# A change to a kernel

A Trainium2 kernel in Tile. Each change is traced through the code before it is run; then its result is given, and at the end why.

## The inputs

From the reference program:

~~~python
D_MODEL = 1024
BATCH = 1
SEQ = 1024
DEPTH = 1
EPS = 1e-6
POOL_WINDOWS = (2, 4, 8, 16)
N_POOL_GROUPS = len(POOL_WINDOWS)
POOL_WIDTH = D_MODEL // 2
POOL_GC = POOL_WIDTH // N_POOL_GROUPS
HEAD_DIM = 64
N_Q_HEADS = (D_MODEL // 2) // HEAD_DIM
N_KV_HEADS = 2
GROUP = N_Q_HEADS // N_KV_HEADS
ATTN_WIDTH = N_Q_HEADS * HEAD_DIM
KV_WIDTH = N_KV_HEADS * HEAD_DIM
WINDOW = 128
BLOCK = 128
NEG_INF = -1e30
ROPE_THETA = 500000.0
ROT_DIM = HEAD_DIM // 4
N_BRANCHES = 2
GATE_WIDTH = N_BRANCHES * D_MODEL
IN_SPLITS = (POOL_WIDTH, POOL_WIDTH + ATTN_WIDTH, POOL_WIDTH + ATTN_WIDTH + KV_WIDTH,
             POOL_WIDTH + ATTN_WIDTH + 2 * KV_WIDTH)
IN_WIDTH = POOL_WIDTH + ATTN_WIDTH + 2 * KV_WIDTH + GATE_WIDTH
D_FF = 4 * D_MODEL
kernel_name = "hybrid_pool_swa_sink_gated_block"
_drawn_inputs = setup_inputs
def setup_inputs(seed: int = 0) -> dict:
    key = jax.random.key(seed)
    ks = jax.random.split(key, 16)
    nrm = jax.random.normal
    f32 = jnp.float32
    def gain(k):
        return 1.0 + 0.1 * nrm(k, (DEPTH, D_MODEL), f32)
    return {
        "x": nrm(ks[0], (BATCH, SEQ, D_MODEL), f32),
        "g_mix_pre": gain(ks[1]),
        "w_in": nrm(ks[2], (DEPTH, D_MODEL, IN_WIDTH), f32) * D_MODEL ** -0.5,
        "b_in": 0.02 * nrm(ks[3], (DEPTH, IN_WIDTH), f32),
        "w_pool": nrm(ks[4], (DEPTH, N_POOL_GROUPS, POOL_GC, POOL_GC), f32) * POOL_GC ** -0.5,
        "pool_scale": 1.0 + 0.1 * nrm(ks[5], (DEPTH, POOL_WIDTH), f32),
        "attn_sinks": 0.5 * nrm(ks[6], (DEPTH, N_Q_HEADS), f32),
        "w_branch_pool": nrm(ks[7], (DEPTH, POOL_WIDTH, D_MODEL), f32) * POOL_WIDTH ** -0.5,
        "w_branch_attn": nrm(ks[8], (DEPTH, ATTN_WIDTH, D_MODEL), f32) * ATTN_WIDTH ** -0.5,
        "w_out": nrm(ks[9], (DEPTH, D_MODEL, D_MODEL), f32) * D_MODEL ** -0.5,
        "g_mix_post": gain(ks[10]),
        "g_mlp_pre": gain(ks[11]),
        "w_up": nrm(ks[12], (DEPTH, D_MODEL, D_FF), f32) * D_MODEL ** -0.5,
        "w_down": nrm(ks[13], (DEPTH, D_FF, D_MODEL), f32) * D_FF ** -0.5,
        "g_mlp_post": gain(ks[14]),
    }
def setup_inputs(seed=0):
    import zlib
    import numpy as np
    out = dict(_drawn_inputs(seed))
    spreads = {}
    factors = {'b_in': 3.3, 'attn_sinks': 8.0}
    for name, (base, spread) in spreads.items():
        noise = np.random.default_rng([zlib.crc32(name.encode()), seed]).standard_normal(out[name].shape)
        drawn = base * np.exp(spread * noise) if base else spread * noise
        out[name] = __import__('jax').numpy.asarray(drawn.astype(out[name].dtype))
    for name, factor in factors.items():
        out[name] = (out[name] * factor).astype(out[name].dtype)
    return out
~~~

## The kernel

This version passes the check below. Parts that the changes do not touch are left out, as marked.

~~~python
import numpy as np
from contextlib import ExitStack
import concourse.bass as bass
import concourse.tile as tile
from concourse import mybir
from concourse._compat import with_exitstack
F32 = mybir.dt.float32
F32R = mybir.dt.float32r
AF = mybir.ActivationFunctionType
ALU = mybir.AluOpType
AX = mybir.AxisListType
P = 128
S = 1024
D = 1024
NT = S // P
NK = D // P
EPS = 1e-6
NEG = -1e30
WINDOWS = (2, 4, 8, 16)
NH = 8
HD = 64
ROT = 16
THETA = 500000.0
F = 4096
NF = F // P
HEAD_ORDER = (0, 4, 1, 5, 2, 6, 3, 7)
PASSES = ((0, 0), (0, 1), (1, 0))
C_ID = 0
C_MASK = C_ID + P
C_COS = C_MASK + 2 * P
C_SIN = C_COS + NT * 8
C_CNT = C_SIN + NT * 8
C_N = C_CNT + 16
V_G = 0
V_BU = V_G + 8
V_BG = V_BU + 4
V_PS = V_BG + 16
V_ONE = V_PS + 4
V_N = V_ONE + 1
@with_exitstack
def block_kernel(ctx: ExitStack, tc, xt, x, consts, vecs, sinks, b_qkv, g_post, g_mlp, g_mlp_post,
# ... lines 42 to 44 left out
    cp = ctx.enter_context(tc.tile_pool(name="cp", bufs=1))
    bcp = ctx.enter_context(tc.tile_pool(name="bcp", bufs=2))
    st = ctx.enter_context(tc.tile_pool(name="st", bufs=3))
    wp = ctx.enter_context(tc.tile_pool(name="wp", bufs=6))
    sp = ctx.enter_context(tc.tile_pool(name="sp", bufs=3))
    psa_pool = tc.tile_pool(name="psa", bufs=1, space=bass.MemoryType.PSUM)
# ... lines 51 to 53 left out
    def nm(s):
        cnt[0] += 1
        return f"{s}_{cnt[0]}"
    def stage(shape):
        return st.tile([P] + shape, F32, tag="st", name=nm("st"))
    def wslot(shape):
        return wp.tile([P] + shape, F32R, tag="wh", name=nm("wh"))
    yp_pool = tc.tile_pool(name="yy", bufs=4, side="right")
    yy = yp_pool.__enter__()
    ga_ = ctx.enter_context(tc.tile_pool(name="ga", bufs=6))
    ap_pool = tc.tile_pool(name="ap", bufs=1)
    ap_ = ap_pool.__enter__()
    def at(tag, bufs, shape, dt=F32):
        return ap_.tile([P] + shape, dt, tag=tag, name=nm(tag), bufs=bufs)
    def bank(tag, shape=None):
        return psum["pool"].tile([P] + (shape or [512]), F32, tag=tag, name=nm(tag), bufs=psum["bufs"][tag])
    def small(n=8, tag="sm"):
        return sp.tile([P, n], F32, tag=tag, name=nm(tag))
    def flat(t):
        return t.rearrange("p a b -> p (a b)")
    def f32(ap):
        return ap.bitcast(F32)
    def split(hi, lo, src, eng=dve, first=None):
        if first is None:
            act.copy(hi, src)
        else:
            first.tensor_copy(hi, src)
        eng.tensor_tensor(lo, src, f32(hi), ALU.subtract)
    def rsqrt(out_r, sums, n):
# ... lines 83 to 96 left out
    ROOT_D = D ** -0.5
# ... lines 98 to 116 left out
    cst = cp.tile([P, C_N], F32, name="cst")
    vec = cp.tile([P, V_N], F32, name="vec")
    snk = cp.tile([P, NH], F32, name="snk")
    nsnk = cp.tile([P, NH], F32, name="nsnk")
    r1 = cp.tile([P, NT], F32, name="r1")
    eps = cp.tile([P, 1], F32, name="eps")
    dve.memset(eps, EPS)
    pad = sp.tile([P, 32], F32, name="pad", bufs=1)
# ... lines 125 to 127 left out
    ident = cst[:, C_ID:C_ID + P]
    from_prev = cst[:, C_MASK:C_MASK + P].bitcast(mybir.dt.uint32)
    own_t = cst[:, C_MASK + P:C_MASK + 2 * P]
    neg = pad[:, :1]
    def bcast(src, n):
        t = bcp.tile([P, 1024], F32, tag="bc", name=nm("bc"))
        nc.sync.dma_start(t[:, :n], src.unsqueeze(0).broadcast_to([P, n]))
        return t
    xpool = tc.tile_pool(name="xp", bufs=16, side="right", reuse_waits="tile")
    xp = xpool.__enter__()
    xs_ = []
    wq, wkv = [], []
    nc.sync.dma_start(vec, vecs)
    def mm_q(n, k, bq):
        for j, (xh, h) in enumerate(PASSES):
            pe.matmul(bq, xs_[k][n // 4][:, xh, n % 4 * P:(n % 4 + 1) * P], wq[k][:, h, :],
                      start=k == 0 and j == 0, stop=k == NK - 1 and j == 2)
    def bkv_of(n):
        return bkv[n // 2 * 2][:, n % 2, :] if n < 4 else bkv[n][:, 0, :]
    def mm_kv(n, k, joint=False):
        for j, (xh, h) in enumerate(PASSES):
            pe.matmul(bkv_of(n), xs_[k][n // 4][:, xh, n % 4 * P:(n % 4 + 1) * P],
                      wkv[k // 2][:, h, k % 2, :], start=k == 0 and j == 0 and not (joint and n % 2),
                      stop=k == NK - 1 and j == 2 and not (joint and n % 2 == 0))
    bq01 = bank("sc", [2, 512])
    bq = {0: bq01[:, 0, :], 1: bq01[:, 1, :], 2: bank("mm"), 3: bank("mm")}
    bkv = {0: bank("at", [2, 256]), 2: bank("at", [2, 256])}
    bss = bank("at", [NT])
    sq = at("qkv", 3, [S])
    ones = vec[:, V_ONE:V_ONE + 1]
    for k in range(NK):
# ... lines 159 to 167 left out
        halves_ = [xp.tile([P, 2, 512], F32R, tag="x", name=nm("x")) for _ in range(2)]
        gk = vec[:, V_G + k:V_G + k + 1]
        q = wslot([2, 512]) if k < 6 else ga_.tile([P, 2, 512], F32R, tag="ga", name=nm("wq"))
        if k % 2 == 0:
            wkv.append(ga_.tile([P, 2, 2, 256], F32R, tag="ga", name=nm("wkv")))
# ... lines 173 to 182 left out
        else:
            act.activation(xs, xs, AF.Square)
            (pool if k < NK - 1 else dve).tensor_tensor(sq, sq, xs, ALU.add)
        xs_.append(halves_)
        wq.append(q)
# ... lines 188 to 203 left out
    for th in range(2):
        for kh in range(2):
            y[th][kh] = yy.tile([P, 2, 512], F32, tag="y", name=nm("y"))
    qts = {}
    tfs = {}
    def pre_qkv(n):
# ... lines 210 to 219 left out
        b = sp.tile([P, 10, 2, 8], F32, tag="rb", name=nm("rb"), bufs=1)
# ... lines 221 to 226 left out
    def split_v(src, tag, bufs):
        t = at(tag, bufs, [2, 3, HD], F32R)
        pool.memset(f32(t[:, :, 1, :]), 0.0)
        split(t[:, 0, ::2, :], t[:, 1, ::2, :], src, pool, pool)
        return t.rearrange("p l a d -> p l (a d)")
    def post_qkv(n):
        tf = tfs.pop(n)
        t = tf[:, :768].rearrange("p (h d) -> p h d", d=HD)
        if n:
            bt, bk = bank("at"), bank("at")
        else:
            b = bank("sc", [2, 512])
            bt, bk = b[:, 0], b[:, 1]
        for m in range(4):
# ... lines 241 to 256 left out
    SCALE = HD ** -0.5
    def wide(ap):
        return ap.unsqueeze(1).unsqueeze(1).broadcast_to([P, 2, 2, P])
    def score(n, g):
# ... lines 261 to 265 left out
        s4 = scores[n][:, :, 2 * g:2 * g + 2, :]
        sb = bank("sc", [2, 2, 256])
        for i in range(2):
            m = 2 * g + i
# ... lines 270 to 277 left out
    def score_prev(n, g):
        s4, other = prev.pop((n, g))
        dve.copy_predicated(s4, wide(from_prev), other)
    def softmax_max(n):
        s8 = scores[n].rearrange("p a b k -> p (a b) k")
        nmx, es, den = (sp.tile([P, NH], F32, tag=t, name=nm(t)) for t in ("nmx", "es", "den"))
        dve.tensor_reduce(nmx, s8, AX.X, ALU.max)
        dve.scalar_tensor_tensor(nmx, nmx, -SCALE, nsnk, ALU.mult, ALU.min)
        dve.tensor_tensor(es, snk, nmx, ALU.add)
        soft[n] = s8, nmx, es, den
    def softmax_exp(n, heads):
        s8, nmx, es, den = soft[n]
        if heads[0] == 0:
            act.activation(es, es, AF.Exp)
        for h in heads:
            act.activation(s8[:, h], s8[:, h], AF.Exp, scale=SCALE, bias=nmx[:, h:h + 1], accum_out=den[:, h:h + 1])
    def softmax_scale(n):
        s8, nmx, es, den = soft.pop(n)
        dve.tensor_tensor(den, den, es, ALU.add)
        dve.reciprocal(den, den)
        dve.tensor_tensor(s8, s8, den.unsqueeze(2).broadcast_to([P, NH, P]), ALU.mult)
    probs = {}
    def attend_t(n):
        s8 = scores.pop(n)
        pt = [at("s4", 4, [NH, P], F32R) for _ in range(2)]
        for kv in range(2):
            b = bank("at", [4, P])
            for m in range(4):
                pe.transpose(b[:, m], s8[:, kv, m], ident)
            split(*(t[:, 4 * kv:4 * kv + 4] for t in pt), b)
        probs[n] = pt, None
    def attend_own(n):
        if n:
            pt = probs[n][0]
            pc = [at("s4", 4, [NH, P], F32R) for _ in range(2)]
            for t, s in zip(pc, pt):
                dve.tensor_tensor(t, f32(s), own_t.unsqueeze(1).broadcast_to([P, NH, P]), ALU.mult)
            probs[n] = pt, pc
    def attend_v(n):
        pt, pc = probs.pop(n)
        yb = bank("at", [4, P])
        mms = [(v, p, kv, j) for v, p in (((vs[n - 1], pt), (dvs[n], pc)) if n else ((vs[0], pt),))
               for j in ((0, 0), (1, 0), (0, 1)) for kv in range(2)]
        for j, (v, p, kv, (vh, ph)) in enumerate(mms):
            pe.matmul(yb.rearrange("p m q -> p (m q)"), v[:, vh, kv * HD:kv * HD + P],
                      p[ph][:, 4 * kv:4 * kv + 4].rearrange("p i q -> p (i q)"), start=j == 0, stop=j == len(mms) - 1)
        c = (n % 4) * P
        for g in range(2):
            act.copy(y[n // 4][g][:, :, c:c + P], yb[:, 2 * g:2 * g + 2])
    rb = bcp.tile([P, 1024], F32, tag="bc", name="rb_all")
    def make_rb():
        for th in range(2):
            b = bank("mm")
            for i in range(4):
                n = 4 * th + i
                pe.transpose(b[:, i * P:(i + 1) * P], r1[:, n:n + 1].broadcast_to([P, P]), ident)
            act.copy(rb[:, th * 512:(th + 1) * 512], b)
    def load_w(src, shape):
        ws = stage(shape)
        nc.sync.dma_start(ws, src)
        hi, lo = wslot(shape), wslot(shape)
        split(hi, lo, ws)
        return hi, lo
    def mm_fm(bs, whi, wlo, rhs, nk):
        for k in range(nk):
            for th in range(2):
                for hl in range(2):
                    pe.matmul(bs[th], whi[:, k, :], rhs(k, hl, th), start=k == 0 and hl == 0, stop=False)
            for th in range(2):
                pe.matmul(bs[th], wlo[:, k, :], rhs(k, 0, th), start=False, stop=k == nk - 1)
    def xr(k, hl, th):
        return xs_[k][th][:, hl, :]
    OPERAND = {1: "B11", 2: "B21", 3: "B22", 4: "T4", 5: "T1", 6: "T2", 7: "T3"}
    class Pairs:
        def __init__(self, src, big, result, close_first, close0, close1):
            self.src, self.big, self.result = src, big, result
            self.close_first, self.close0, self.close1 = close_first, close0, close1
            self.X = {n: [None] * 4 for n in OPERAND.values()}
            self.raw, self.w, self.sums, self.f0, self.b1 = {}, {}, {}, {}, {}
        def load(self, f, t=None):
            t = stage([NK, P]) if t is None else t
            nc.sync.dma_start(t, self.src[f])
            self.raw[f] = t
        def operand(self, p, i):
            r0, r1_ = self.raw[2 * p], self.raw.get(2 * p + 1)
            if i in (5, 6, 3):
                if p not in self.sums:
                    self.sums[p] = ga_.tile([P, 2, 4, P], F32, tag="ga", name=nm("ws"))
                    dve.tensor_tensor(self.sums[p][:, 0], r1_[:, :4], r1_[:, 4:], ALU.add)
                src, s2 = self.sums[p][:, 0], self.sums[p][:, 1]
                if i == 6:
                    dve.tensor_tensor(s2, src, r0[:, :4], ALU.subtract)
                    src = s2
                elif i == 3:
                    src = r0[:, 4:]
                    dve.tensor_tensor(src, src, s2, ALU.subtract)
            elif i == 7:
                src = r0[:, :4]
                dve.tensor_tensor(src, r0[:, :4], r1_[:, :4], ALU.subtract)
            else:
                src = r0[:, :4] if i == 1 else r0[:, 4:] if i == 2 else r1_[:, 4:]
            t = self.big([2, 4, P]) if i in (5, 6, 7) and p else wslot([2, 4, P])
            split(t[:, 0], t[:, 1], src)
            self.w[p, i] = t
        def prepare(self, p):
            self.load(2 * p)
            self.operand(p, 1)
            self.operand(p, 2)
        def mm(self, b, p, i, kts=range(4), after=False):
            w, xo = self.w[p, i], self.X[OPERAND[i]]
            for kt in kts:
                for j, (wh, xh) in enumerate(PASSES):
                    pe.matmul(b, w[:, wh, kt, :], xo[kt][:, xh, :], start=not after and kt == 0 and j == 0,
                              stop=kt == 3 and j == 2, skip_group_check=after)
        def m1(self, p, b, f=None):
            self.b1[p] = b
            self.mm(b, p, 1)
            self.f0[p] = self.result() if f is None else f
            act.copy(self.f0[p][:, 512:], b)
        def m2(self, p):
            b = self.b1.pop(p)
            self.mm(b, p, 2, after=True)
            self.close_first(self.f0[p][:, :512], b)
        def rest(self, p, f1, b6, b7, b5, done=(), then=None, b4=None):
            f0 = self.f0.pop(p)
            u2 = f0[:, 512:]
            if 6 not in done:
                self.mm(b6, p, 6)
            dve.tensor_tensor(u2, u2, b6, ALU.add)
            if p in self.b1:
                self.f0[p] = f0
                self.m2(p)
            if 7 not in done:
                self.mm(b7, p, 7)
            v7 = f1[:, 512:] if b4 is None else f1[:, :512]
            dve.tensor_tensor(v7, u2, b7, ALU.add)
            if then:
                then()
            self.mm(b5, p, 5)
            dve.tensor_tensor(f1[:, 512:], v7, b5, ALU.add)
            if b4 is None:
                self.mm(b7, p, 4, after=True)
                dve.tensor_tensor(f1[:, :512], u2, b7, ALU.add)
            else:
                self.mm(b4, p, 4)
                dve.tensor_tensor(v7, v7, b4, ALU.add)
            self.close1(2 * p + 1, f1)
            self.mm(b5, p, 3, after=True)
            dve.tensor_tensor(u2, u2, b5, ALU.add)
            self.close0(2 * p, f0)
    wu, wb = {}, {}
    late, between = [], ([], [])
    def flush(todo):
        while todo:
            todo.pop(0)()
    def ar(shape):
        return ga_.tile([P] + shape, F32R, tag="ga", name=nm("ar"))
    def load_u(gi):
        ws = stage([NK, P])
        nc.sync.dma_start(ws, w_u[gi])
        def parts():
            wu[gi] = wslot([NK, P]), wslot([NK, P])
            split(*wu[gi], ws)
        between[1].append(parts)
    def load_wb(gi):
        ws = stage([D])
        nc.sync.dma_start(ws, w_bp[gi])
        def parts():
            hi, lo = wb[gi] = wslot([D]), wslot([D])
            sc = vec[:, V_PS + gi:V_PS + gi + 1]
            act.activation(hi, ws, AF.Identity, scale=sc)
            dve.scalar_tensor_tensor(lo, ws, sc, f32(hi), ALU.mult, ALU.subtract)
        between[0].append(parts)
    def u_half(gi, th):
        if th == 0:
            ut[gi] = ga_.tile([P, S], F32, tag="ga", name=nm("u"))
        (whi, wlo), u = wu[gi], ut[gi]
        sl = slice(th * 512, (th + 1) * 512)
        b = bank("mm")
        mms = [(k, xh, 0) for k in range(NK) for xh in range(2)] + [(k, 0, 1) for k in range(NK)]
        for j, (k, xh, h) in enumerate(mms):
            pe.matmul(b, (whi, wlo)[h][:, k, :], xr(k, xh, th), start=j == 0, stop=j == len(mms) - 1)
            if j == 7:
                flush(between[th])
            if j % 2:
                yield 2 * 0.227
        dve.tensor_tensor(u[:, sl], b, rb[:, sl], ALU.mult)
        if th == 1 and gi < 2:
            nc.sync.dma_start(u_dram[gi], u)
        elif th == 1:
            us[gi] = u
    def wb_half(gi, dj):
        if dj == 0:
            wt[gi] = ga_.tile([P, D], F32, tag="ga", name=nm("wt"))
        (whi, wlo), t = wb[gi], wt[gi]
        sl = slice(dj * 512, (dj + 1) * 512)
        b = bank("mm")
        for j, (ph, w) in enumerate(((0, whi), (1, whi), (0, wlo))):
            pe.matmul(b, wpts[0][:, ph, gi, :], w[:, sl], start=j == 0, stop=j == 2)
        yield 3 * 0.227
        def out():
            act.copy(t[:, sl], b)
            if dj == 1:
                nc.sync.dma_start(wbp_dram[:, :, gi, :].rearrange("m c n -> c m n"),
                                  t.rearrange("c (m n) -> c m n", n=P))
        between[dj].append(out)
    us, ut, wt, wpts = {}, {}, {}, []
    def others():
        for n in range(4, NT):
            flush(late)
            bq[n] = bank("mm")
            for k in range(NK):
                mm_q(n, k, bq[n])
                yield 3 * 0.227
            if n == NT - 1:
                load_u(3)
                flush(between[1])
            bkv[n] = bank("at" if n == 4 else "mm", [1, 256])
            for k in range(NK):
                mm_kv(n, k)
                yield 3 * 0.12
            if n == 4:
                late.append(lambda: pre_qkv(4))
            else:
                pre_qkv(n)
        wps = stage([4, P])
        nc.sync.dma_start(wps, w_pool)
        between[0].append(lambda: split(wpt[:, 0], wpt[:, 1], wps))
        wpt = bcp.tile([P, 2, 4, P], F32R, tag="bc", name="wpt")
        wpts.append(wpt)
        for gi in (3, 2, 1, 0):
            load_wb(gi)
            if gi:
                load_u(gi - 1)
            yield from u_half(gi, 0)
            if gi < 3:
                yield from wb_half(gi + 1, 1)
            yield from u_half(gi, 1)
            yield from wb_half(gi, 0)
        yield from wb_half(0, 1)
    stream = others()
    owed = [0.0]
    def fill(t):
        owed[0] += t
        while owed[0] > 0:
            c = next(stream, None)
            if c is None:
                owed[0] = 0.0
                return
            owed[0] -= c
    def pool_in(gi, u, place):
        w = WINDOWS[gi]
        act.activation(u, u, AF.Identity, bias=vec[:, V_BU + gi:V_BU + gi + 1])
        src, step = u, 1
        while step < w:
            t = place()
            dve.tensor_tensor(t[:, step:], src[:, step:], src[:, :S - step], ALU.add)
            dve.tensor_copy(t[:, :step], src[:, :step])
            src, step = t, 2 * step
            yield
        dve.scalar_tensor_tensor(u[:, w - 1:], src[:, w - 1:], 1.0 / w, u[:, w - 1:], ALU.mult, ALU.subtract)
        dve.tensor_tensor(src[:, :w - 1], src[:, :w - 1], cst[:, C_CNT:C_CNT + w - 1], ALU.mult)
        dve.tensor_tensor(u[:, :w - 1], src[:, :w - 1], u[:, :w - 1], ALU.subtract)
        yield
    def y_place():
        return flat(yy.tile([P, 2, 512], F32, tag="y", name=nm("t")))
    def gate_first(f, b):
        dve.tensor_tensor(f, b, rb[:, :512], ALU.mult)
    def gate_close(m, f):
        act.activation(f, f, AF.Sigmoid, bias=vec[:, V_BG + m:V_BG + m + 1])
        nc.scalar.dma_start(z_dram[m], f)
    def gate_close0(m, f):
        dve.tensor_tensor(f[:, 512:], f[:, 512:], rb[:, 512:], ALU.mult)
        gate_close(m, f)
    def gate_close1(m, f):
        dve.tensor_tensor(f, f, rb, ALU.mult)
        gate_close(m, f)
    def gate_result():
        return flat(yy.tile([P, 2, 512], F32, tag="y", name=nm("z")))
    gt = Pairs(w_g, ar, gate_result, gate_first, gate_close0, gate_close1)
    raw_x = {}
    def load_x(kt, place):
        for k in (kt, 4 + kt):
            t = place()
            nc.sync.dma_start(t, xt[k])
            raw_x.setdefault(kt, []).append(t)
    def build_gate(kt, place):
        ab = raw_x.pop(kt)
        act.activation(ab[0], ab[0], AF.Identity, scale=vec[:, V_G + kt:V_G + kt + 1])
        gb = vec[:, V_G + 4 + kt:V_G + 5 + kt]
        a0, a1, b0, b1 = (t[:, th * 512:(th + 1) * 512] for t in ab for th in range(2))
        dve.tensor_tensor(a0, a1, a0, ALU.subtract)
        dve.scalar_tensor_tensor(a1, b1, gb, a1, ALU.mult, ALU.subtract)
        dve.scalar_tensor_tensor(b1, b1, gb, a0, ALU.mult, ALU.subtract)
        dve.scalar_tensor_tensor(b0, b0, gb, b1, ALU.mult, ALU.subtract)
        for name, src in (("T2", b1), ("T1", a0), ("T3", a1), ("T4", b0)):
            t = place()
            split(t[:, 0, :], t[:, 1, :], src)
            gt.X[name][kt] = t
    for kt in range(4):
        for n, (k, th) in (("B11", (kt, 0)), ("B21", (4 + kt, 0)), ("B22", (4 + kt, 1))):
            gt.X[n][kt] = xs_[k][th]
    LOW, HIGH = range(4), range(4, 8)
    with tc.manual_schedule(engines={mybir.EngineType.PE, mybir.EngineType.DVE, mybir.EngineType.Activation}):
        pre_qkv(0)
        pre_qkv(1)
        fill(5.4)
        post_qkv(0)
        pre_qkv(2)
        fill(2.8)
        score(0, 0)
        score_prev(0, 0)
        pre_qkv(3)
        score(0, 1)
        score_prev(0, 1)
        post_qkv(1)
        softmax_max(0)
        make_rb()
        softmax_exp(0, range(3))
        fill(3.0)
        score(1, 0)
        score_prev(1, 0)
        softmax_exp(0, range(3, 8))
        post_qkv(2)
        fill(0.7)
        score(1, 1)
        softmax_scale(0)
        score_prev(1, 1)
        softmax_max(1)
        fill(3.7)
        sums = {}
        def pump(k, gi):
            if gi not in sums:
                sums[gi] = pool_in(gi, us[gi], y_place)
            for _ in range(k):
                next(sums[gi])
        for n in range(NT):
            attend_t(n)
            if n == 0:
                softmax_exp(1, LOW)
            if n + 2 < NT:
                score(n + 2, 0)
            if n + 1 < NT:
                softmax_exp(n + 1, HIGH)
            if n + 2 < NT:
                score_prev(n + 2, 0)
            attend_own(n)
            if n + 1 < NT:
                softmax_scale(n + 1)
            flush(late)
            if n in (4, 5):
                pump(1, 3)
            elif n == 6:
                pump(1, 2)
            fill(3.8)
            if n + 2 < NT:
                score(n + 2, 1)
                score_prev(n + 2, 1)
                softmax_max(n + 2)
            if n + 3 < NT:
                post_qkv(n + 3)
            if n + 2 < NT:
                softmax_exp(n + 2, LOW)
            if n == 4:
                pump(1, 3)
            elif n == 5:
                pump(2, 3)
                nc.sync.dma_start(u_dram[3], us.pop(3))
            elif n == 6:
                pump(2, 2)
                load_x(0, lambda: at("qkv", 3, [S]))
            elif n == 7:
                pump(1, 2)
                nc.sync.dma_start(u_dram[2], us.pop(2))
                gt.prepare(0)
            fill(3.0 if n == NT - 1 else 4.4)
            attend_v(n)
            if n % 4 == 3:
                for kh in range(2):
                    nc.sync.dma_start(y_dram[n // 4 * 2 + kh], flat(y[n // 4][kh]))
        gt.prepare(1)
        fill(1e3)
        flush(between[0])
        flush(between[1])
        gt.prepare(2)
        build_gate(0, lambda: xp.tile([P, 2, 512], F32R, tag="x", name=nm("T")))
    ap_pool.__exit__(None, None, None)
    psa_pool.__exit__(None, None, None)
    psum["pool"] = ctx.enter_context(tc.tile_pool(name="ps", bufs=4, space=bass.MemoryType.PSUM,
                                                reuse_waits="tile"))
    psum["bufs"] = {"at": 4, "mm": 4}
    gp_pool = tc.tile_pool(name="gp", bufs=17, reuse_waits="tile")
    gp = gp_pool.__enter__()
    def g32(shape):
        return gp.tile([P] + shape, F32, tag="g", name=nm("g"))
    def gr(shape):
        return gp.tile([P] + shape, F32R, tag="g", name=nm("gr"))
    NG0, NHELD = 8, 5
    def first(p):
        gt.m1(p, bank("mm"), g32([S]) if 2 <= p < NHELD else None)
    def second(p):
        gt.m2(p)
        if p >= NHELD:
            nc.scalar.dma_start(z_dram[2 * p], gt.f0.pop(p))
    with tc.manual_schedule(engines={mybir.EngineType.PE}):
        first(0)
        first(1)
        first(2)
        second(0)
        gt.prepare(3)
        load_x(1, lambda: g32([S]))
        build_gate(1, lambda: gr([2, 512]))
        first(3)
        second(1)
        gt.prepare(4)
        first(4)
        second(2)
        gt.prepare(5)
        load_x(2, lambda: g32([S]))
        build_gate(2, lambda: gr([2, 512]))
        first(5)
        second(3)
        gt.prepare(6)
        first(6)
        second(4)
        load_x(3, lambda: ga_.tile([P, S], F32, tag="ga", name=nm("xr")))
        build_gate(3, lambda: gr([2, 512]))
        gt.prepare(7)
        first(7)
        second(5)
        second(6)
        second(7)
    asp = [[None, None], [None, None]]
    def load_attn():
        for kh in range(2):
            for th in range(2):
                ws = stage([2, 512])
                nc.sync.dma_start(flat(ws), y_dram[2 * th + kh])
                hi = xp.tile([P, 2, 512], F32R, tag="x", name=nm("yahi"))
                lo = xp.tile([P, 2, 512], F32R, tag="x", name=nm("yalo"))
                split(hi, lo, ws)
                asp[th][kh] = (hi, lo)
    for p in range(8):
        if NHELD <= p + 1 < 8:
            gt.f0[p + 1] = gate_result()
            nc.sync.dma_start(gt.f0[p + 1], z_dram[2 * p + 2])
        gt.load(2 * p)
        gt.load(2 * p + 1, g32([NK, P]) if p > 2 else None)
        for i in (6, 7, 5, 4, 3) if p < NG0 else (1, 6, 2, 7, 5, 4, 3):
            gt.operand(p, i)
        tag = "at" if p % 2 == 0 else "mm"
        if p >= NG0:
            gt.m1(p, bank(tag))
        gt.rest(p, gate_result(), bank(tag), bank(tag), bank(tag), then=load_attn if p == 7 else None)
    def gate_load(m):
        t = g32([S])
        nc.sync.dma_start(t, z_dram[m])
        return t
    def branch(w, rhs, z):
        whi, wlo = load_w(w, [4, P])
        bs = [bank("mm"), bank("mm")]
        mm_fm(bs, whi, wlo, rhs, 4)
        for th in range(2):
            sl = slice(th * 512, (th + 1) * 512)
            dve.tensor_tensor(z[:, sl], z[:, sl], bs[th], ALU.mult)
        return z
    def pool_part(gi):
        u = yy.tile([P, S], F32, tag="y", name=nm("d"))
        nc.sync.dma_start(u, u_dram[gi])
        if gi < 2:
            for _ in pool_in(gi, u, y_place):
                pass
        hi = xp.tile([P, S], F32R, tag="x", name=nm("yphi"))
        lo = xp.tile([P, S], F32R, tag="x", name=nm("yplo"))
        split(hi, lo, u)
        ysp[gi] = hi, lo
    ysp, za = {}, []
    for m in range(8):
        za.append(branch(w_ba[m], lambda k, hl, th: asp[th][k // 2][hl][:, k % 2, :], gate_load(8 + m)))
        if m in (2, 3, 5, 6):
            pool_part({2: 1, 3: 0, 5: 2, 6: 3}[m])
    mg = []
    def merge(m, zp):
        mt = []
        for th in range(2):
            sl = slice(th * 512, (th + 1) * 512)
            (pool if m < 6 else dve).tensor_tensor(zp[:, sl], zp[:, sl], za[m][:, sl], ALU.add)
            t = ar([2, 512]) if th == 1 and 1 <= m <= 6 else gr([2, 512])
            split(t[:, 0, :], t[:, 1, :], zp[:, sl])
            mt.append(t)
        mg.append(mt)
    wos = []
    def load_wo(k, tile_):
        s_ = stage([D])
        nc.sync.dma_start(s_, w_o[k])
        hi, lo = tile_("wohi"), tile_("wolo")
        split(hi, lo, s_)
        wos.append((hi, lo))
    def wo_early(name):
        return yy.tile([P, D], F32R, tag="y", name=nm(name))
    for m in range(8):
        if m in (4, 6):
            load_wo(m // 2 - 2, wo_early)
        zp = branch(wbp_dram[m], lambda k, hl, th: ysp[k][hl][:, th * 512:(th + 1) * 512], gate_load(m))
        if m < 7:
            merge(m, zp)
    xpool.__exit__(None, None, None)
    xqpool = tc.tile_pool(name="xq", bufs=4, side="right", reuse_waits="tile")
    xq = xqpool.__enter__()
    opool = tc.tile_pool(name="wo", bufs=12, side="right", reuse_waits="tile")
    wo = opool.__enter__()
    for k in range(2, NK):
        if k == 3:
            merge(7, zp)
            gpost_b = bcast(g_post, D)
            gmlp_b = bcast(g_mlp, D)
        load_wo(k, lambda name: wo.tile([P, D], F32R, tag="wo", name=nm(name)))
    def mean_sq(src_halves, junk_halves):
        a = small(2, "sq")
        for i in range(2):
            act.activation(junk_halves[i], src_halves[i], AF.Square, scale=ROOT_D, accum_out=a[:, i:i + 1])
        b = small()[:, :1]
        dve.tensor_scalar(b, a[:, 0:1], EPS, None, ALU.add)
        r = small(1, "rr")
        rsqrt_sum(r, a[:, 1:2], b)
        return r
    def halves(t):
        return t[:, :512], t[:, 512:]
    hs = [None] * NT
    obs = {}
    def out_mm(n, ks):
        th, i = n // 4, n % 4
        if n not in obs:
            tag = "at" if n in (0,) else "mm"
            obs[n] = bank(tag), bank(tag)
        for k in ks:
            for hl in range(2):
                l = mg[k][th][:, hl, i * P:(i + 1) * P]
                for whl in range(2 - hl):
                    for dj in range(2):
                        pe.matmul(obs[n][dj], l, wos[k][whl][:, dj * 512:(dj + 1) * 512],
                                  start=k == 0 and hl == 0 and whl == 0, stop=k == NK - 1 and hl == 1)
    def out_post(n):
        bs = obs.pop(n)
        xs = stage([D])
        nc.sync.dma_start(xs, x[n])
        t = xq.tile([P, D], F32, tag="x1", name=nm("x1"))
        r = mean_sq(bs, halves(t))
        for dj in range(2):
            sl = slice(dj * 512, (dj + 1) * 512)
            dve.scalar_tensor_tensor(t[:, sl], bs[dj], r, gpost_b[:, sl], ALU.mult, ALU.mult)
        dve.tensor_tensor(t, t, xs, ALU.add)
        nc.sync.dma_start(x1_dram[n], t)
        hs[n] = t, xs
    def out_norm(n):
        t, xs = hs[n]
        r = mean_sq(halves(t), halves(xs))
        dve.scalar_tensor_tensor(t, t, r, gmlp_b, ALU.mult, ALU.mult)
        hs[n] = t
    raw = [None] * 4
    def tr_block(th, k):
        b = bank("at", [4, P])
        for i in range(4):
            pe.transpose(b[:, i, :], hs[4 * th + i][:, k * P:(k + 1) * P], ident)
        return flat(b)
    def build_first():
        for kt in range(4):
            raw[kt] = g32([2, 512])
            for h, name in ((0, "B11"), (1, "B21")):
                b = tr_block(0, 4 * h + kt)
                t = gr([2, 512])
                split(t[:, 0, :], t[:, 1, :], b)
                act.copy(raw[kt][:, h, :], b)
                X[name][kt] = t
    def build_second(kt):
        b12, b22 = tr_block(1, kt), tr_block(1, 4 + kt)
        if kt % 2:
            tmp = stage([2, 512])
        else:
            tmp = ga_.tile([P, 2, 512], F32, tag="ga", name=nm("tt"))
        r11, r21 = raw[kt][:, 0, :], raw[kt][:, 1, :]
        t3, t2 = tmp[:, 0, :], tmp[:, 1, :]
        act.copy(t3, b12)
        dve.tensor_tensor(r11, b12, r11, ALU.subtract)
        dve.tensor_tensor(t2, b22, r11, ALU.subtract)
        dve.tensor_tensor(t3, b22, t3, ALU.subtract)
        dve.tensor_tensor(r21, r21, t2, ALU.subtract)
        for name, src in (("T2", t2), ("T1", r11), ("T3", t3), ("B22", b22), ("T4", r21)):
            if name == "B22":
                t = ar([2, 512])
            else:
                t = (yy.tile([P, 2, 512], F32R, tag="y", name=nm(name)) if kt == 0 else
                     fp.tile([P, 2, 512], F32R, tag="T", name=nm(name)))
            split(t[:, 0, :], t[:, 1, :], src)
            X[name][kt] = t
    def up_close_first(f, b):
        act.activation(f, b, AF.Relu)
    f_odd = {}
    def up_close0(m, f):
        act.activation(f[:, 512:], f[:, 512:], AF.Relu)
        act.activation(f, f, AF.Square)
        def store():
            g = f_odd.pop(m + 1)
            t = g32([2, 512])
            s4 = bcp.tile([P, 1024], F32, tag="bc", name=nm("s4"))[:, :512]
            dve.tensor_tensor(t[:, 0, :], f[:, 512:], g[:, 512:], ALU.add)
            dve.tensor_tensor(t[:, 1, :], t[:, 0, :], f[:, :512], ALU.subtract)
            dve.tensor_tensor(f[:, 512:], f[:, :512], f[:, 512:], ALU.subtract)
            dve.tensor_tensor(s4, g[:, :512], t[:, 1, :], ALU.subtract)
            fd = f_dram[m // 2]
            q = nc.sync if m < NF - 2 else nc.scalar
            q.dma_start(fd[:, 4:6, :], t)
            q.dma_start(fd[:, 0:2, :], f.rearrange("p (a b) -> p a b", b=512))
            q.dma_start(fd[:, 6, :], s4)
        stores.append(store)
    stores = []
    def flush():
        while stores:
            stores.pop()()
    def up_close1(m, f):
        act.activation(f, f, AF.Relu)
        act.activation(f, f, AF.Square)
        f_odd[m] = f
        nc.scalar.dma_start(f_dram[m // 2][:, 2:4, :], f.rearrange("p (a b) -> p a b", b=512))
    def up_big(shape):
        return xq.tile([P] + shape, F32R, tag="x1", name=nm("wx"))
    up = Pairs(w_up, up_big, lambda: g32([S]), up_close_first, up_close0, up_close1)
    X = up.X
    for ks in (range(NK - 1), range(NK - 1, NK)):
        out_mm(0, ks)
        out_mm(1, ks)
# ... lines 909 to 912 left out
    for n in range(2, NT):
        if n == 5:
            out_mm(n, range(0))
            build_first()
            out_mm(n, range(0, NK))
        else:
            out_mm(n, range(NK))
        out_post(n)
        out_norm(n)
        if n == 5:
            for p in range(3):
                up.prepare(p)
    opool.__exit__(None, None, None)
    fpool = tc.tile_pool(name="fp", bufs=12, side="right", reuse_waits="tile")
    fp = fpool.__enter__()
    gfin_b = bcast(g_mlp_post, D)
    NP = NF // 2
    NF0 = 5
    A_OF = {1: 0, 7: 1, 2: 2, 4: 3, 5: 4, 6: 5, 3: 6}
    B_OF = {"B11": (0, 0), "B12": (0, 1), "B21": (1, 0), "B22": (1, 1)}
    NS = NF // 4
# ... lines 934 to 936 left out
    def f_block(c, s_):
        return f_rows[s_, c]
    def w_block(name, s_):
        h, dj = B_OF[name]
        return w_rows[s_, h][:, :, dj * 512:(dj + 1) * 512]
    up.prepare(3)
    up.prepare(4)
    up.load(0)
    up.load(1)
    for p in range(4):
        up.m1(p, bank("mm"))
    def first_kt(kt):
        up.mm(b6, 0, 6, (kt,))
        up.mm(b7, 0, 7, (kt,))
    build_second(0)
    up.m2(0)
    up.m1(4, bank("mm"))
    build_second(1)
    up.operand(0, 6)
    up.m2(1)
    b6, b7 = bank("at"), bank("at")
    build_second(2)
    for i in (7, 5, 4, 3):
        up.operand(0, i)
    up.m2(4)
    up.m2(2)
# ... lines 963 to 968 left out
    def load_pair(p):
        up.load(2 * p)
        up.load(2 * p + 1, g32([NK, P]))
    load_pair(1)
    up.rest(0, ga_.tile([P, S], F32, tag="ga", name="f1_first"), b6, b7, bank("at"), done=(6, 7),
            b4=bank("mm"))
    for p in range(1, NP):
        first = p < NF0
        for i in (6, 7, 5, 4, 3) if first else (1, 6, 2, 7, 5, 4, 3):
            up.operand(p, i)
        tag = "at" if p % 2 == 0 else "mm"
        if p == NP - 1:
            for s_, (ft, wt) in ((0, (stage([2, 512]), stage([2, 512]))), (1, (stage([2, 512]), g32([2, 512]))),
                                 (2, (g32([2, 512]), g32([2, 512])))):
                nc.sync.dma_start(ft, f_block(A_OF[1], s_))
                nc.sync.dma_start(wt, w_block("B11", s_))
                early_raw[s_] = ft, wt
            fo = wslot([2, 512]), wslot([2, 512])
            split(*fo, early_raw[0][0])
            wo_ = gr([2, 512]), gr([2, 512])
            split(*wo_, early_raw[0][1])
            opers[1, 0] = fo, wo_
        if p < NP - 1:
            load_pair(p + 1)
        if not first:
            up.m1(p, bank(tag))
        flush()
        up.rest(p, g32([S]), bank(tag), bank(tag), bank(tag))
    flush()
    fpool.__exit__(None, None, None)
# ... lines 999 to 1001 left out
    rpool = tc.tile_pool(name="rp", bufs=24, side="right", reuse_waits="tile")
    rp = rpool.__enter__()
    dl = ctx.enter_context(tc.tile_pool(name="dl", bufs=16, reuse_waits="tile"))
    def acc4(name):
        return [dl.tile([P, 512], F32, tag="acc", name=nm(name), bufs=16) for _ in range(4)]
    def raw_tile():
        return dl.tile([P, 2, 512], F32, tag="raw", name=nm("raw"), bufs=4)
    sq = sp.tile([P, 2, NT], F32, tag="fsq", name="fsq", bufs=1)
    rr = sp.tile([P, NT], F32, tag="frr", name="frr", bufs=1)
    junk = dl.tile([P, 512], F32, tag="junk", name="junk", bufs=1)
    res, xf = {}, {}
    def resident(name, s_):
        t = rp.tile([P, 2, 512], F32, tag="w", name=nm(name))
        nc.sync.dma_start(t, w_block(name, s_))
        res[name, s_] = t
    def streamed(name, s_):
        t = raw_tile()
        nc.sync.dma_start(t, w_block(name, s_))
        return t
    def operands(i, s_):
# ... lines 1022 to 1024 left out
        else:
# ... lines 1026 to 1029 left out
            if i == 1:
                wt = res["B11", s_]
            elif i == 5:
                resident("B12", s_)
                wt = res["B11", s_]
                dve.tensor_tensor(wt, res["B12", s_], wt, ALU.subtract)
            elif i == 2:
                wt = streamed("B21", s_)
            elif i == 3:
                resident("B22", s_)
                wt = res["B22", s_]
            elif i == 6:
                wt = res["B11", s_]
                dve.tensor_tensor(wt, res["B22", s_], wt, ALU.subtract)
            elif i == 7:
                wt = res["B12", s_]
                dve.tensor_tensor(wt, res["B22", s_], wt, ALU.subtract)
# ... lines 1047 to 1054 left out
    def down_mm(i, s_, bs, after, order):
        for s2, k2, t in order:
            fo, wo_ = opers[i, s2]
            for j, (fh, wh) in enumerate(PASSES):
                pe.matmul(bs[t], fo[fh][:, k2, t * P:(t + 1) * P], wo_[wh][:, k2, :],
                          start=not after and s2 == 0 and k2 == 0 and j == 0,
                          stop=s2 == NS - 1 and k2 == 1 and j == 2, skip_group_check=after)
    def fin_sq(n, dj, v):
        act.activation(junk, v, AF.Square, scale=ROOT_D, accum_out=sq[:, dj, n:n + 1])
    def fin_gain(dj, o, v):
        dve.tensor_tensor(o, v, gfin_b[:, dj * 512:(dj + 1) * 512], ALU.mult)
    def fin_half(n, dj, v):
        fin_sq(n, dj, v)
        fin_gain(dj, v, v)
    def load_x1(n):
        t = rp.tile([P, 2, 512], F32, tag="w", name=nm("xf"))
        nc.sync.dma_start(flat(t), x1_dram[n])
        xf[n] = t
    def add_eps(ns, dj):
        dve.tensor_scalar(sq[:, dj, ns], sq[:, dj, ns], EPS, None, ALU.add)
    def fin_out(n, hv):
        if n not in xf:
            t = stage([2, 512])
            nc.sync.dma_start(flat(t), x1_dram[n])
            xf[n] = t
        for dj in (1, 0):
            o = xf[n][:, dj, :]
            dve.scalar_tensor_tensor(o, hv[dj][n % 4], rr[:, n:n + 1], o, ALU.mult, ALU.add)
            (nc.scalar if dj and n == NT - 1 else nc.sync).dma_start(out[n][:, dj * 512:(dj + 1) * 512], o)
    PRODUCTS = (1, 5, 2, 3, 6, 7, 4)
    LATE = 3
# ... lines 1086 to 1088 left out
    AHEAD = 2
# ... lines 1090 to 1092 left out
    for j, (i, s_) in enumerate(steps):
        if j + AHEAD < len(steps):
            operands(*steps[j + AHEAD])
        if s_ == 0 and i not in (2, 3):
            tag = "mm" if i in (5, 7) else "at"
            banks[i] = [bank(tag) for _ in range(4)]
        bs = banks[{2: 1, 3: 5}.get(i, i)]
        if i != 4 or s_ < NS - LATE:
            down_mm(i, s_, bs, i in (2, 3), [(s_, k2, t) for k2 in range(2) for t in range(4)])
            if s_ < NS - 1:
                continue
        elif s_ < NS - 1:
            continue
        for t in range(4):
            if i == 1:
                act.copy(u[t], bs[t])
            elif i == 5:
                act.copy(v[t], bs[t])
            elif i == 2:
                act.copy(c11[t], bs[t])
                fin_half(t, 0, c11[t])
            elif i == 3:
                act.copy(c12[t], bs[t])
            elif i == 6:
                dve.tensor_tensor(u[t], u[t], bs[t], ALU.add)
                dve.tensor_tensor(c12[t], c12[t], u[t], ALU.add)
                dve.tensor_tensor(v[t], v[t], u[t], ALU.add)
                fin_half(t, 1, c12[t])
            elif i == 7:
                dve.tensor_tensor(v[t], v[t], bs[t], ALU.add)
                dve.tensor_tensor(u[t], u[t], bs[t], ALU.add)
# ... lines 1124 to 1142 left out
def _layout(inputs):
# ... lines 1144 to 1149 left out
    def fm(w, nm_):
        kk = w.shape[0] // P
        return c(w.reshape(kk, P, nm_, P).transpose(2, 1, 0, 3))
# ... lines 1153 to 1169 left out
    return [
        ("xt", c(x.T).reshape(NK, P, S)),
        ("x", x.reshape(NT, P, D)),
        ("consts", consts),
# ... lines 1174 to 1178 left out
        ("g_mlp_post", a["g_mlp_post"][0]),
        ("w_qkv", c(np.concatenate([q, w_in[:, 1024:1280]], axis=1)).reshape(NK, P, 768)),
        ("w_u", fm(w_in[:, :512], 4)),
        ("w_g", fm(w_in[:, 1280:], 16)),
        ("w_pool", c(a["w_pool"][0].transpose(2, 0, 1))),
        ("w_bp", a["w_branch_pool"][0].reshape(4, P, D)),
        ("w_ba", fm(a["w_branch_attn"][0].reshape(NH, HD, D)[list(HEAD_ORDER)].reshape(512, D), 8)),
        ("w_o", a["w_out"][0].reshape(NK, P, D)),
        ("w_up", fm(a["w_up"][0], NF)),
        ("w_dn", a["w_down"][0].reshape(NF, P, D)),
    ]
def kernel(**inputs):
    import concourse.bacc as bacc
    from concourse.bass_utils import run_bass_kernel_spmd
    nc = bacc.Bacc("TRN2", target_bir_lowering=False, num_devices=1, dynamic_dma_scratch_size=1024)
    arrays, args = {}, []
    for name, arr in _layout(inputs):
        arrays[f"in_{name}_dram"] = np.ascontiguousarray(arr)
        args.append(nc.dram_tensor(f"in_{name}_dram", arr.shape, F32, kind="ExternalInput").ap())
    x1 = nc.dram_tensor("x1_dram", (NT, P, D), F32, kind="Internal").ap()
    spill = nc.dram_tensor("spill_dram", (24, P, S), F32, kind="Internal").ap()
    wbp = nc.dram_tensor("wbp_dram", (8, P, 4, P), F32, kind="Internal").ap()
    fd = nc.dram_tensor("f_dram", (NF // 2, P, 7, 512), F32, kind="Internal").ap()
    out = nc.dram_tensor("out_0_dram", (NT, P, D), F32, kind="ExternalOutput").ap()
    with tile.TileContext(nc) as tc:
        block_kernel(tc, *args, x1, spill, wbp, fd, out)
    r = run_bass_kernel_spmd(nc, [arrays], core_ids=[0])
    return r.results[0]["out_0_dram"].reshape(1, S, D)
~~~

## The check

Each version is built for the chip and then run in the instruction-level simulator with its race detector on. The run must end, and the outputs must be finite and agree with the reference within bounds. A version can fail by a data race, a semaphore race, a deadlock, NaN or inf, wrong values, a read of memory that it has not written, or a refusal by the build. The simulator fills memory that was never written with NaN and refuses most reads of bytes that still belong to an earlier tile. Tile gives a tile its slot at its first write; tiles of one tag take their slots in the order in which the code first writes them, while other ready work may be reordered; a deadlock over slots is found when the kernel is built. The race detector takes semaphore waits and drains, with what follows from them, as order. Queue order serves between TensorE's matmuls and transposes, except in the row-tile case below; on another engine it does not order a compute instruction's write after an earlier compute instruction's read, whatever the distance. It also counts as data races, when nothing orders them, two engines on one PSUM bank and 32-partition quadrant, reads included; two matmuls from different row tiles of one tiling mode into one bank and quadrant; and two Pool instructions in which different Q7 cores both read or both write the same 16 partitions, the cores being counted from each operand's start partition. A wait on an engine's compute instruction covers its earlier compute instructions. Most reads of SBUF or PSUM bytes last written under another tensor's name are refused, padding included.

## Change 1, to the kernel above

~~~diff
--- before.py
+++ after.py
@@ -570,10 +570,12 @@
         dve.scalar_tensor_tensor(a1, b1, gb, a1, ALU.mult, ALU.subtract)
         dve.scalar_tensor_tensor(b1, b1, gb, a0, ALU.mult, ALU.subtract)
         dve.scalar_tensor_tensor(b0, b0, gb, b1, ALU.mult, ALU.subtract)
+        yield
         for name, src in (("T2", b1), ("T1", a0), ("T3", a1), ("T4", b0)):
             t = place()
             split(t[:, 0, :], t[:, 1, :], src)
             gt.X[name][kt] = t
+        yield
     for kt in range(4):
         for n, (k, th) in (("B11", (kt, 0)), ("B21", (4 + kt, 0)), ("B22", (4 + kt, 1))):
             gt.X[n][kt] = xs_[k][th]
@@ -660,7 +662,8 @@
         flush(between[0])
         flush(between[1])
         gt.prepare(2)
-        build_gate(0, lambda: xp.tile([P, 2, 512], F32R, tag="x", name=nm("T")))
+        for _ in build_gate(0, lambda: xp.tile([P, 2, 512], F32R, tag="x", name=nm("T"))):
+            pass
     ap_pool.__exit__(None, None, None)
     psa_pool.__exit__(None, None, None)
     psum["pool"] = ctx.enter_context(tc.tile_pool(name="ps", bufs=4, space=bass.MemoryType.PSUM,
@@ -679,34 +682,30 @@
         gt.m2(p)
         if p >= NHELD:
             nc.scalar.dma_start(z_dram[2 * p], gt.f0.pop(p))
-    with tc.manual_schedule(engines={mybir.EngineType.PE}):
+    def later_builds():
+        for kt in (1, 2, 3):
+            load_x(kt, lambda: g32([S]) if kt < 3 else ga_.tile([P, S], F32, tag="ga", name=nm("xr")))
+            yield from build_gate(kt, lambda: gr([2, 512]))
+    with tc.manual_schedule(engines={mybir.EngineType.PE, mybir.EngineType.DVE, mybir.EngineType.Activation}):
+        builds = later_builds()
         first(0)
         first(1)
-        first(2)
-        second(0)
-        gt.prepare(3)
-        load_x(1, lambda: g32([S]))
-        build_gate(1, lambda: gr([2, 512]))
-        first(3)
-        second(1)
-        gt.prepare(4)
-        first(4)
-        second(2)
-        gt.prepare(5)
-        load_x(2, lambda: g32([S]))
-        build_gate(2, lambda: gr([2, 512]))
-        first(5)
-        second(3)
-        gt.prepare(6)
-        first(6)
-        second(4)
-        load_x(3, lambda: ga_.tile([P, S], F32, tag="ga", name=nm("xr")))
-        build_gate(3, lambda: gr([2, 512]))
-        gt.prepare(7)
-        first(7)
-        second(5)
-        second(6)
-        second(7)
+        for p in range(NG0):
+            if p + 2 < NG0:
+                first(p + 2)
+                next(builds)
+            if p + 3 < NG0:
+                gt.load(2 * p + 6)
+                gt.operand(p + 3, 1)
+            second(p)
+            if p + 3 < NG0:
+                gt.operand(p + 3, 2)
+            elif p == 5:
+                gt.load(0)
+                gt.load(1)
+                gt.operand(0, 6)
+            elif p == 6:
+                gt.operand(0, 7)
     asp = [[None, None], [None, None]]
     def load_attn():
         for kh in range(2):
@@ -721,13 +720,12 @@
         if NHELD <= p + 1 < 8:
             gt.f0[p + 1] = gate_result()
             nc.sync.dma_start(gt.f0[p + 1], z_dram[2 * p + 2])
-        gt.load(2 * p)
-        gt.load(2 * p + 1, g32([NK, P]) if p > 2 else None)
-        for i in (6, 7, 5, 4, 3) if p < NG0 else (1, 6, 2, 7, 5, 4, 3):
+        if p:
+            gt.load(2 * p)
+            gt.load(2 * p + 1, g32([NK, P]) if p > 2 else None)
+        for i in (6, 7, 5, 4, 3) if p else (5, 4, 3):
             gt.operand(p, i)
         tag = "at" if p % 2 == 0 else "mm"
-        if p >= NG0:
-            gt.m1(p, bank(tag))
         gt.rest(p, gate_result(), bank(tag), bank(tag), bank(tag), then=load_attn if p == 7 else None)
     def gate_load(m):
         t = g32([S])
~~~

### Trace

1. The diff, hunk by hunk.
   - `build_gate` gains two bare `yield`s, one after the four DVE combinations and one after the four `split`s. It becomes a generator.
   - The `build_gate(0, ...)` call is now exhausted by a `for`.
   - `later_builds` chains `load_x` and `build_gate` for kt 1, 2, 3. Raw tiles are "g" for kt 1, 2 and "ga" for kt 3; results are "g".
   - The second manual block now fixes PE, DVE and Activation, where it fixed PE only. Its body becomes a loop over p in 0..7, with `gt.load`/`gt.operand` interleaved (tags "st", "wh", "ga", "y", banks "mm").
   - `load(0)`, `load(1)`, `operand(0, 6)` and `operand(0, 7)` move into that block.
   - The `rest` loop skips those for p = 0, and the dead `m1` call (p >= NG0 = 8 never holds) is removed.

2. Generator count. Each kt yields twice, so three builds give six yields. `next(builds)` runs for p = 0..5, six times. kt 1 is at p = 0 and 1, kt 2 at p = 2 and 3, kt 3 at p = 4 and 5. The T tiles of kt 3 are stored in `gt.X` before the sixth yield. No StopIteration arises and no operand is missing when `rest(0)` begins. Closed.

3. "wh", 6 slots. On entry (0,1),(0,2),(1,1),(1,2),(2,1),(2,2) fill it.
   - Trip p = 0: `operand(3, 1)` can take the slot of (0,1), read by `first(0)` earlier. `operand(3, 2)` follows `second(0)`, the last reader of (0,2).
   - Trip p = 3: (6,1) follows `first(3)` and (6,2) follows `second(3)`.
   - At p = 5, (0,6) is the 17th tile and can take the slot of (5,1), read by `first(5)`. (0,7) at p = 6 follows `second(5)`, the reader of (5,2).
   - Every needed release comes from code written earlier. Closed.

4. "st", 3 slots. Each `gt.load(2 * p + 6)` tile is read only by `operand(p + 3, 1)` and `operand(p + 3, 2)`, in the same trip. At p = 5 `load(0)` and `load(1)` take two slots, read until `operand(0, 3)` in the later loop. No other stage is requested between. Values: operand 6 reads r0[:, :4] before operand 7 overwrites it with r0 - r1, and 5, 4, 3 follow as before. Closed.

5. "g", 17 slots. f0[2], f0[3], f0[4] take 3. The T tiles take 4 per kt, 12 in all, and raw pairs for kt 1 and 2 take 2 while alive. The peak while kt 2 is split is 3 + 4 + 2 + 4 = 13, and after kt 3 it is 15. "ga" holds two raw tiles for kt 3 and the sums of pair 0, with 6 slots. Fits.

6. PSUM "mm", 4 banks. `first(p + 2)` opens a bank while those of p and p + 1 are still open, so three are live. `m2` adds to the same bank after `act.copy` has read it, a tracked dependency. Closed.

7. "y", 4 slots: who holds them? `m1` does `self.f0[p] = self.result() if f is None else f`. `first` passes a "g" tile only for `2 <= p < NHELD`, with NHELD = 5. So f0[0], f0[1], f0[5], f0[6], f0[7] come from `gate_result`, tag "y": five tiles for four slots. f0[0] and f0[1] are read in `rest(0)` and `rest(1)`, written after the whole block, so they stay. f0[5] is first written by `act.copy(self.f0[p][:, 512:], b)` in `first(5)` at p = 3, and f0[6] in `first(6)` at p = 4. Neither is released before its own `second`, which ends with `nc.scalar.dma_start(z_dram[2 * p], gt.f0.pop(p))`.

8. Trip p = 5 in code order: `first(7)`, sixth `next(builds)`, `second(5)`, then the loads. `first(7)` issues its PE matmuls, which need no "y" slot, then `act.copy` into f0[7]. All four "y" slots are held by f0[0], f0[1], f0[5], f0[6]. The copy must wait for one, and the first that could be freed is f0[5].

9. What frees f0[5]? `second(5)` runs the `m2` matmuls, then `gate_first` on DVE writes f0[5][:, :512], then the DMA from nc.scalar reads f0[5]. Activation is now among the fixed engines, so this DMA is issued after everything written earlier for that engine, including the copy into f0[7]. The copy waits for the DMA, and the DMA stands behind the copy.

10. Could the DMA be exempt from the fixed order, so that the cycle dissolves? The DVE side answers. Between `first(7)` and `second(5)` stand the four `split`s of kt 3: `act.copy(hi, src)` on Activation, then `eng.tensor_tensor(lo, src, f32(hi), ALU.subtract)` on DVE. The `act.copy` of each follows the blocked copy on ACT. The DVE subtract waits for it, and `gate_first` for pair 5 follows that subtract on DVE, which is fixed as well. So f0[5] cannot even be completed before the copy into f0[7] runs. The second cycle needs no assumption about DMAs.

11. Does the version before contain the same cycle? Its order also has `first(7)` before `second(5)`, but only PE was fixed. `first(7)`'s matmuls do not depend on the "y" slot. The ACT copy could therefore be placed after `gate_first` and the z_dram store of pair 5, which then free the slot. The added engines remove that freedom. This difference is a cause, not a coincidence of slot counts.

12. Could a "y" slot be free by some other route? The pool has `bufs=4`. The attention tiles and pooling scratch in it have no role here, and any of them still unreleased would only tighten it. `gt.f0.pop` is called only for p >= 5, and `rest` is outside the block. No route exists.

13. Remaining places. For p = 0 the `rest` loop uses `(5, 4, 3)`, with 6 and 7 present in `gt.w`. DVE and ACT operands of the moved code are SBUF or PSUM tiles as before, none on Pool. No new race or illegal operand shows.

14. Forecast: the only fault found is the slot cycle at trip p = 5, certain under the fixed order of ACT and DVE: copy into f0[7] → slot of f0[5] → `second(5)` → ACT work behind that copy. It is met while the schedule is built, before any value is computed, so it should appear as a deadlock over slots of tag "y".

Verdict before the run: it deadlocks (chance of passing: 4 in 100).

### Result

The version deadlocked.

~~~text
DeadlockException: Deadlock detected!
Tile bc_611_3859 (needed by I-3860, InstDMACopy from kernel.py::134) is waiting for a slot of tag 'bc' of pool 'bcp' (bufs=2); all of that tag's slots are held by bc_610_3857, rb_all_468.
Tile z_358_2272 (needed by I-2273, InstTensorCopy from kernel.py::396) is waiting for a slot of tag 'y' of pool 'yy' (bufs=4); all of that tag's slots are held by z_315_2011, z_317_2026, z_342_2179, z_351_2227.
Tile st_376_2430 (needed by I-2431, InstDMACopy from kernel.py::359) is waiting for a slot of tag 'st' of pool 'st' (bufs=3); all of that tag's slots are held by st_363_2300, st_364_2302, st_375_2428.
If the tiles on a line above must be live at the same time, raise bufs= for their tag or give some of them another tag.
  line 1201, in kernel: with tile.TileContext(nc) as tc:
~~~

## Trying a fix

Steps 7 to 11 found it: z_358_2272 is f0[7], refused by yy's four slots, held by f0[0], f0[1], f0[5], f0[6]; the waits for st_376 and bc_611 follow. Tag "g" has room for f0[1], which keeps the new fixed order intact.

~~~diff
--- before.py
+++ after.py
@@ -678,5 +678,5 @@
     NG0, NHELD = 8, 5
     def first(p):
-        gt.m1(p, bank("mm"), g32([S]) if 2 <= p < NHELD else None)
+        gt.m1(p, bank("mm"), g32([S]) if 1 <= p < NHELD else None)
     def second(p):
         gt.m2(p)
~~~

Tag "y" then holds f0[0], f0[5], f0[6] and f0[7], exactly four. Tag "g" peaks at four f0 tiles and twelve T tiles, 16 of 17; the raw pairs for kt 1 and 2 are released earlier, and load(7) can take the last slot. No space is added. The risk is a second slot cycle or a race that the early deadlock hid; the recounts of "wh", "st", "ga" and "mm" show none. Chance of passing: 88 in 100.

The patched version passed the check.

The pass confirms that moving f0[1] to tag "g" removes the slot cycle, and the run shows none behind it; it does not test the margins of the other tags one by one, and the patched version was not run on a chip. The patch cures the fault. DVE and Activation stay in the fixed order, and no part of the change is given up. The price is one more "g" slot, 16 of 17 at the peak of the block.

## Why change 1 failed

The rule comes from Tile: a tile takes its slot at its first write, and where all slots of the tag are held that write waits until an earlier tile of the tag is released. In a fixed order, the releasing instruction must not stand behind the waiting write or behind work that depends on it. Before the change only PE was fixed in this block, so the close and the store of pair 5 could be placed ahead of the copy of pair 7.

On a chip. The build stops while the instructions are being ordered, so no program exists and nothing reaches a chip.

The trace in hindsight. The forecast of the trace was right. Steps 7 to 10 decided it: five 'y' results for four slots, then the ordering on ACT and DVE that keeps `second(5)` behind the copy into f0[7].

Step 9 leaned on the order of a DMA issued from nc.scalar; step 10 added the path through the `split`s, which needs no such assumption. Step 11's comparison fits the earlier version passing. The result settles step 12's doubt about another free 'y' slot: none was free. The 'st' wait does not contradict step 4: by name count `st_363_2300` and `st_364_2302` are `gt.load(0)` and `gt.load(1)`, and `st_376_2430` is the second load of pair 1. The patched version passed with one result fewer on 'y', which bears out the count in step 7.

To carry over. When `tc.manual_schedule` is widened to more engines, recount for each tag the tiles live in written order on those engines, and check that the instruction freeing a slot does not stand, through the fixed orders and the dependencies, behind the first write that waits for it.
